# A change to a kernel

A Trainium2 kernel in Tile for eight cores. Each change is traced through the code before it is run; then its result is given, and at the end why.

## The inputs

From the reference program:

~~~python
D_MODEL = 1024
BATCH = 1
SEQ = 512
DEPTH = 1
N_META = 16
BLOCK = 128
N_PAD = BLOCK - N_META
EPS = 1e-6
N_BRANCH = 4
SB_DIM = 64
SB_HEADS = D_MODEL // 128
SB_W = SB_HEADS * SB_DIM
RET_QK = 64
RET_V = 128
RET_HEADS = D_MODEL // 256
RET_QK_W = RET_HEADS * RET_QK
RET_V_W = RET_HEADS * RET_V
RW_DIM = 64
RW_HEADS = D_MODEL // 128
RW_W = RW_HEADS * RW_DIM
RW_W_LORA = 64
RW_A_LORA = 64
RW_V_LORA = 32
RW_G_LORA = 128
RW_IN = 3 * RW_W + RW_W_LORA + RW_A_LORA + RW_G_LORA
RW_LN_EPS = 64e-5
SW_DIM = 64
SW_QH = D_MODEL // 128
SW_KVH = SW_QH // 4
SW_G = SW_QH // SW_KVH
SW_Q_W = SW_QH * SW_DIM
SW_KV_W = SW_KVH * SW_DIM
WINDOW = 128
D_FF = 4 * D_MODEL
IN_SIZES = (SB_W, SB_W, SB_W,
            RET_QK_W, RET_QK_W, RET_V_W, RET_V_W,
            RW_IN,
            SW_Q_W, SW_KV_W, SW_KV_W,
            N_BRANCH * D_MODEL)
N_IN = 3 * SB_W + 2 * RET_QK_W + 2 * RET_V_W + RW_IN + SW_Q_W + 2 * SW_KV_W + N_BRANCH * D_MODEL
~~~

The reference program's inputs, by name, type and shape, before any split over the cores:

~~~text
x: bfloat16 [1, 512, 1024]
meta: bfloat16 [16, 1024]
norm1_g: bfloat16 [1, 1024]
w_in: bfloat16 [1, 1024, 9728]
rw_mu: bfloat16 [1, 1792]
rw_w0: bfloat16 [1, 512]
rw_w2: bfloat16 [1, 64, 512]
rw_a0: bfloat16 [1, 512]
rw_a2: bfloat16 [1, 64, 512]
rw_g2: bfloat16 [1, 128, 512]
rw_kk: bfloat16 [1, 512]
rw_ka: bfloat16 [1, 512]
rw_rk: bfloat16 [1, 8, 64]
rw_ln_g: bfloat16 [1, 512]
rw_ln_b: bfloat16 [1, 512]
rw_v0: bfloat16 [0, 512]
rw_v1: bfloat16 [0, 1024, 32]
rw_v2: bfloat16 [0, 32, 512]
sw_qn_g: bfloat16 [1, 64]
sw_kn_g: bfloat16 [1, 64]
sw_sink: bfloat16 [1, 8]
p_sb: bfloat16 [1, 512, 1024]
p_ret: bfloat16 [1, 512, 1024]
p_rw: bfloat16 [1, 512, 1024]
p_sw: bfloat16 [1, 512, 1024]
w_o: bfloat16 [1, 1024, 1024]
norm2_g: bfloat16 [1, 1024]
w_up: bfloat16 [1, 1024, 4096]
w_down: bfloat16 [1, 4096, 1024]
~~~

## The kernel

This version passes the check below.

~~~python
from contextlib import contextmanager
import numpy as np
import ml_dtypes
import concourse.bass as bass
import concourse.tile as tile
from concourse import mybir
BF = mybir.dt.bfloat16
F32 = mybir.dt.float32
U16 = mybir.dt.uint16
A = mybir.AluOpType
AF = mybir.ActivationFunctionType
AX = mybir.AxisListType
ALL8 = ("core_a", "core_b", "hbm")
GROUPS = [list(range(8))]
C0 = -0.5 * float(np.exp(-0.5))
NEG = -1.0e30
def input_shard_spec():
    last = (None, None, ALL8)
    vec = (None, ALL8)
    return {
        "rw_w0": vec, "rw_a0": vec, "rw_kk": vec, "rw_ka": vec, "rw_ln_g": vec, "rw_ln_b": vec,
        "rw_w2": last, "rw_a2": last, "rw_g2": last, "rw_rk": (None, ALL8, None),
        "sw_sink": vec,
        "p_sb": last, "p_ret": last, "p_rw": last, "p_sw": last,
        "w_up": last, "w_down": last,
    }
def _tables():
    bf = ml_dtypes.bfloat16
    s = np.arange(128)[:, None]
    t = np.arange(128)[None, :]
    ident = np.eye(128, dtype=np.float32)
    strict = (s < t).astype(np.float32)
    incl = (s <= t).astype(np.float32)
    cb = np.concatenate([ident, -strict, incl, strict, incl], axis=1).astype(bf)
    lev = []
    for l in range(7):
        b = 1 << l
        same = (s // (2 * b)) == (t // (2 * b))
        lev.append((same & (s % (2 * b) < b) & (t % (2 * b) >= b)))
    cm = np.zeros((128, 7, 2, 64), np.uint16)
    for l in range(7):
        b = 1 << l
        hi = (np.arange(128) // b) % 2 == 1
        cm[:, l, 0] = lev[l].T[:, ~hi]
        cm[:, l, 1] = lev[l][:, hi]
    cm = cm.reshape(128, -1)
    bias = np.full((8, 128, 384), NEG, np.float32)
    p = np.arange(128)[:, None]
    j = np.arange(128)[None, :]
    for h in range(8):
        sl = 2.0 ** (-8.0 * (h + 1) / 8)
        bias[h, :, 0:128] = np.where(p - j >= 0, -sl * (p - j), NEG)
        bias[h, :, 240:256] = 0.0
        bias[h, :, 256:384] = np.where(p + 128 - j < 128, -sl * (p + 128 - j), NEG)
    tm = np.zeros((128, 2, 129), np.float32)
    tt = np.arange(129)[None, :]
    tm[:, 1] = (s < tt).astype(np.float32) - (s < 64).astype(np.float32)
    tm[:, 0] = tm[:, 1] * (s >= 112)
    dec = np.zeros((8, 2, 528), np.float64)
    i = np.arange(528) - 264
    for c in range(8):
        g = np.log(1.0 - 2.0 ** (-5.0 - (c // 2)))
        dec[c, 0] = np.exp(g * i)
        dec[c, 1] = np.exp(-g * i) * 0.125
    return cb, cm, ident, bias, dec.astype(np.float32), tm.reshape(128, 258)
def build(tc, ins, outs, dbg=None):
    nc = tc.nc
    cb_np, cm_np, id_np, bias_np, dec_np, tm_np = _tables()
    d_cb = nc.inline_tensor(cb_np, name="t_cb")
    d_cm = nc.inline_tensor(cm_np, name="t_cm")
    d_id = nc.inline_tensor(id_np, name="t_id")
    d_bias = nc.inline_tensor(bias_np, name="t_bias")
    d_dec = nc.inline_tensor(dec_np, name="t_dec")
    d_tm = nc.inline_tensor(tm_np, name="t_tm")
    d_cs = nc.inline_tensor(tm_np.sum(0, keepdims=True).astype(ml_dtypes.bfloat16), name="t_cs")
    pid = nc.sync.partition_id()
    with tc.sbuf_pool(name="sb", bufs=1) as P, tc.psum_pool(name="ps", bufs=1) as PP:
        def sb(shape, dt, name, tag=None, bufs=1):
            return P.tile(shape, dt, name=name, tag=tag or name, bufs=bufs)
        cnt = [0]
        def pair(tag="B"):
            return bank(tag=tag + "0"), bank(tag=tag + "1")
        def bank(dt=F32, tag="bank"):
            cnt[0] += 1
            return PP.tile([128, 512] if dt == F32 else [128, 1024], dt, name=f"pk{cnt[0]}", tag=tag, bufs=2 if tag == "bank" else 1)
        turn = [0]
        def any_bank(dt=F32):
            turn[0] += 1
            return bank(dt, ("bank", "mix", "B0", "B1", "bank", "rwk", "A0", "A1")[turn[0] % 8])
        pinned = [False]
        last = [None]
        def behind(ins, prev):
            tc.add_manual_dep(ins.ins, prev.ins.name, mybir.DependencyInfo(mybir.DependencyClass.NoSync, mybir.DependencyReason.DATA), reason="order")
        def pin(ins):
            if pinned[0]:
                if last[0] is not None:
                    behind(ins, last[0])
                last[0] = ins
            return ins
        def mm(out, lhsT, rhs, start=True, stop=True):
            return pin(nc.tensor.matmul(out, lhsT, rhs, start=start, stop=stop))
        def tp(out, in_, idn):
            return pin(nc.tensor.transpose(out, in_, idn))
        @contextmanager
        def later(n=3000):
            was = pinned[0]
            pinned[0] = False
            with tc.high_priority(offset=-n):
                yield
            pinned[0] = was
        dma = nc.sync.dma_start
        onesb = sb([128, 1], BF, "onesb")
        nc.vector.memset(onesb[:], 1.0)
        warm = sb([128, 1], BF, "warm")
        nc.scalar.activation(warm[:], onesb[:], AF.Tanh)
        wz = sb([128, 512], BF, "wz")
        nc.vector.memset(wz[:], 0.0)
        pwz = bank(tag="mix")
        for i in range(18):
            nc.tensor.matmul(pwz[:], wz[:, 0:128], wz[:], start=True, stop=True)
        X = sb([128, 4, 1024], BF, "X")
        FR = sb([128, 4, 1024], BF, "FR")
        XM = sb([128, 1024], BF, "XM")
        nc.vector.memset(XM[:], 0.0)
        xr = ins["x"][0].rearrange("(b p) d -> p b d", p=128)
        g1b = FR[:, 2]
        dma(X[:, 0], xr[:, 0])
        dma(XM[112:128, :], ins["meta"][:, :])
        nc.scalar.dma_start(g1b, ins["norm1_g"][0].partition_broadcast(128))
        dma(X[:, 1], xr[:, 1])
        CB = sb([128, 640], BF, "CB")
        ident = CB[:, 0:128]
        mask4 = CB[:, 128:640]
        nc.scalar.dma_start(ident, d_cb[:, 0:128])
        dma(X[:, 2], xr[:, 2])
        dma(X[:, 3], xr[:, 3])
        wi = ins["w_in"][0].rearrange("(k p) n -> p k n", p=128)
        WZ = sb([128, 8, 640], BF, "WZ")
        WT = sb([128, 8, 512], BF, "WT")
        WG = sb([128, 8, 4, 128], BF, "WG")
        WV2 = sb([128, 8, 64], BF, "WV2")
        def wseg(dst, off):
            dma(dst, wi[:, :, bass.ds(off, dst.shape[-1])])
        PV = sb([128, 16], BF, "PV")
        PL = sb([128, 16], BF, "PL")
        PF = sb([128, 16], F32, "PF")
        nc.vector.memset(PV[:], 0.0)
        nc.vector.memset(PL[:], 0.0)
        mu = ins["rw_mu"][0]
        def pcol(q, t, c, lo, hi, src):
            q(t[lo:hi, c:c + 1], src.unsqueeze(1))
        sd = nc.scalar.dma_start
        gp = nc.gpsimd.dma_start
        W2X = sb([65, 64], BF, "W2X")
        A2X = sb([128, 64], BF, "A2X")
        pcol(gp, PV, 1, 0, 128, mu[1536:1664])
        pcol(gp, PV, 4, 0, 64, ins["rw_a0"][0])
        pcol(gp, PV, 5, 0, 64, ins["rw_kk"][0])
        pcol(gp, PV, 6, 0, 64, ins["rw_ka"][0])
        sd(W2X[0:64, :], ins["rw_w2"][0])
        sd(W2X[64:65, :], ins["rw_w0"][:, :])
        sd(A2X[64:128, :], ins["rw_a2"][0])
        dma(WZ[:, :, 128:384], wi[:, :, 4608:4864])
        pcol(dma, PV, 0, 0, 64, mu[bass.ds(pid * 64, 64)])
        pcol(dma, PV, 0, 64, 128, mu[bass.ds(pid * 64 + 512, 64)])
        wseg(WZ[:, :, 0:64], pid * 64 + 3072)
        wseg(WZ[:, :, 64:128], pid * 64 + 3584)
        TM = sb([128, 2, 129], F32, "TM")
        dma(TM[:], d_tm[:, :].rearrange("p (a t) -> p a t", a=2))
        CSX = sb([65, 2, 129], BF, "CSX")
        dma(CSX[64:65], d_cs[:, :].rearrange("p (a t) -> p a t", a=2))
        dma(mask4, d_cb[:, 128:640])
        wseg(WT[:, :, 448:512], pid * 64 + 4096)
        BR = sb([128, 6, 64], BF, "BR")
        dma(BR[:, 0], mu[bass.ds(pid * 64 + 1024, 64)].partition_broadcast(128))
        CM = sb([128, 7, 2, 64], U16, "CM")
        dma(CM[:], d_cm[:, :].rearrange("p (l a t) -> p l a t", l=7, a=2))
        wseg(WT[:, :, 0:64], pid * 64 + 1024)
        wseg(WT[:, :, 64:128], (pid // 4) * 64 + 5504)
        wseg(WT[:, :, 128:192], pid * 64 + 2048)
        wseg(WT[:, :, 192:256], (pid // 2) * 128 + (1 - pid % 2) * 64 + 2048)
        wseg(WT[:, :, 256:320], pid * 64 + 2560)
        wseg(WT[:, :, 320:384], pid * 64 + 4864)
        wseg(WT[:, :, 384:448], (pid // 4) * 64 + 5376)
        wseg(WZ[:, :, 512:576], pid * 64)
        wseg(WZ[:, :, 576:640], pid * 64 + 512)
        wseg(WZ[:, :, 384:448], (pid // 2) * 64 + 1536)
        wseg(WZ[:, :, 448:512], (pid // 2) * 64 + 1792)
        DEC = sb([128, 528], F32, "DEC")
        for q in range(2):
            dma(DEC[64 * q:64 * q + 64, :], d_dec[bass.ds(pid, 1), q, :][0].partition_broadcast(64))
        SWB = sb([128, 384], F32, "SWB")
        dma(SWB[:], d_bias[bass.ds(pid, 1), :, :][0])
        IDF = sb([128, 128], F32, "IDF")
        dma(IDF[:], d_id[:, :])
        for b in range(4):
            wseg(WG[:, :, b], pid * 128 + 5632 + 1024 * b)
        PW = sb([128, 2, 8, 128], BF, "PW")
        for p0, j0, n in ((0, 0, "p_sb"), (64, 0, "p_ret"), (64, 1, "p_rw"), (0, 1, "p_sw")):
            dma(PW[p0:p0 + 64, j0], ins[n][0].rearrange("(r p) n -> p r n", p=64))
        XO = sb([64, 1024], BF, "XO")
        dma(XO[:], ins["x"][0, bass.ds(pid * 64, 64), :])
        WU = sb([128, 8, 512], BF, "WU")
        dma(WU[:], ins["w_up"][0].rearrange("(k p) n -> p k n", p=128))
        WD = sb([128, 32, 128], BF, "WD")
        dma(WD[:], ins["w_down"][0].rearrange("(k p) n -> p k n", p=128))
        PM = sb([128, 8], F32, "PM")
        mh = sb([128, 16], F32, "mh")
        nc.gpsimd.memset(mh[:], -0.5)
        hT = sb([128, 8, 641], BF, "hT")
        nc.gpsimd.memset(hT[:, :, 0:113], 0.0)
        th = sb([65, 640], BF, "th")
        nc.gpsimd.memset(th[:], 0.0)
        nc.gpsimd.memset(th[64:65, :], 1.0)
        ssx = sb([128, 5], F32, "ssx")
        junk = FR[:, 3]
        rsx = sb([128, 5], F32, "rsx")
        pinned[0] = True
        hc = {}
        pza = zt_ps = None
        hi_ = {}
        def h_stat(c):
            src = XM[:] if c == 0 else X[:, c - 1]
            nc.scalar.activation(junk, src, AF.Square, accum_out=ssx[:, c:c + 1])
            v = nc.vector.tensor_scalar(out=ssx[:, c:c + 1], in0=ssx[:, c:c + 1], scalar1=1.0 / 1024, scalar2=1e-6, op0=A.mult, op1=A.add)
            if c > 1:
                behind(v, hi_[c - 2])
            return nc.gpsimd.tensor_tensor(out=rsx[:, c:c + 1], in0=ssx[:, c:c + 1], in1=mh[:, 0:1], op=A.pow)
        def h_block(c):
            src = XM[:] if c == 0 else X[:, c - 1]
            H = FR[:, c % 2]
            hi_[c] = nc.vector.scalar_tensor_tensor(out=H, in0=src, scalar=rsx[:, c:c + 1], in1=g1b, op0=A.mult, op1=A.mult)
            pt = bank(BF)
            for k in range(8):
                tp(pt[:, k * 128:(k + 1) * 128], H[:, k * 128:(k + 1) * 128], ident)
            pv = pt[:].rearrange("p (k t) -> p k t", k=8)
            if c == 0:
                behind(nc.vector.tensor_copy(hT[:, :, 113:129], pv[:, :, 112:128]), hi_[0])
            else:
                nc.scalar.copy(hT[:, :, 1 + 128 * c:129 + 128 * c], pv)
        def z_block(ps, col, c):
            main, meta = ps
            o = meta[:, 0:16] if c == 0 else main[:, 128 * c - 128:128 * c]
            lo, hi = (113, 129) if c == 0 else (128 * c + 1, 128 * c + 129)
            for k in range(8):
                mm(o, WZ[:, k, col:col + 128], hT[:, k, lo:hi], start=(k == 0), stop=(k == 7))
        pwa = pair("A")
        prk = pair("B")
        h_stat(0)
        for c in range(5):
            if c < 4:
                lastpow = h_stat(c + 1)
            h_block(c)
            if c > 0:
                z_block(pwa, 128, c - 1)
                z_block(prk, 0, c - 1)
        lasth = hi_[4]
        z_block(pwa, 128, 4)
        z_block(prk, 0, 4)
        with tc.issue_after(lastpow.ins):
            pcol(gp, PL, 0, 0, 128, mu[1664:1792])
            pcol(gp, PL, 1, 0, 64, ins["rw_rk"][0, 0])
            gp(BR[:, 1], ins["rw_ln_g"][0].partition_broadcast(128))
            gp(BR[:, 2], ins["rw_ln_b"][0].partition_broadcast(128))
            gp(BR[:, 3], ins["sw_qn_g"][0].partition_broadcast(128))
            gp(BR[:, 4], ins["sw_kn_g"][0].partition_broadcast(128))
            gp(BR[:, 5, 0:1], ins["sw_sink"][0].partition_broadcast(128))
            G2 = sb([128, 64], BF, "G2")
            gp(G2[:], ins["rw_g2"][0])
            N2 = sb([128, 8], BF, "N2")
            gp(N2[:], ins["norm2_g"][0].rearrange("(k p) -> p k", p=128))
            onesf = sb([128, 528], F32, "onesf")
            nc.gpsimd.memset(onesf[:], 1.0)
            KR = sb([64, 5, 2, 128], BF, "KR")
            BK = sb([64, 5, 2, 128], BF, "BK")
            sqk = sb([64, 640], BF, "sqk")
            rkp = sb([64, 640], BF, "rkp")
            for tt in (KR, BK):
                nc.gpsimd.memset(tt[:, 0, :, 0:112], 0.0)
            nc.gpsimd.memset(sqk[:, 0:112], 0.0)
            nc.gpsimd.memset(rkp[:, 0:112], 0.0)
            T = sb([128, 5, 128], BF, "T")
            TT = sb([128, 5, 128], BF, "TT")
            XS = sb([128, 5, 128], BF, "XS")
            nc.gpsimd.memset(XS[:], 0.0)
            for tt in (T, TT):
                nc.gpsimd.tensor_copy(tt[:], ident.unsqueeze(1).to_broadcast([128, 5, 128]))
        def shift_mix(ps, m, m1, out):
            main, meta = ps
            t = sb([128, 528], F32, f"smt{cnt[0]}", "smt", 2)
            nc.scalar.activation(t[:, 0:16], meta[:, 0:16], AF.Identity, scale=m1)
            nc.scalar.activation(t[:, 16:528], main[:], AF.Identity, scale=m1)
            nc.vector.tensor_copy(out[:, 0:1], t[:, 0:1])
            nc.vector.scalar_tensor_tensor(out=out[:, 1:17], in0=meta[:, 0:16], scalar=m, in1=t[:, 1:17], op0=A.mult, op1=A.add)
            nc.vector.scalar_tensor_tensor(out=out[:, 17:528], in0=main[:, 0:511], scalar=m, in1=t[:, 17:528], op0=A.mult, op1=A.add)
        with tc.issue_after(lasth.ins):
            nc.vector.tensor_copy(PF[:], PV[:])
            nc.vector.tensor_scalar(out=PM[:, 0:3], in0=PF[:, 0:3], scalar1=-1.0, scalar2=1.0, op0=A.mult, op1=A.add)
            nc.vector.tensor_scalar(out=PM[:, 3:5], in0=PF[:, 3:5], scalar1=0.5, scalar2=None, op0=A.mult)
            nc.vector.tensor_scalar(out=PM[:, 5:6], in0=PF[:, 6:7], scalar1=0.5, scalar2=None, op0=A.mult)
            nc.vector.tensor_scalar(out=PM[:, 6:7], in0=PF[:, 6:7], scalar1=-0.5, scalar2=1.0, op0=A.mult, op1=A.add)
            wv2f = sb([128, 64], BF, "wv2f")
            WV1 = sb([128, 8, 64], BF, "WV1")
            nc.vector.tensor_scalar(out=wv2f[:], in0=BR[:, 0], scalar1=-1.0, scalar2=1.0, op0=A.mult, op1=A.add)
            nc.vector.tensor_tensor(out=WV2[:], in0=WT[:, :, 448:512], in1=BR[:, 0].unsqueeze(1).to_broadcast([128, 8, 64]), op=A.mult)
            nc.vector.tensor_tensor(out=WV1[:], in0=WT[:, :, 448:512], in1=wv2f[:].unsqueeze(1).to_broadcast([128, 8, 64]), op=A.mult)
        VR = sb([128, 5, 64], BF, "VR")
        V4 = sb([128, 5, 256], BF, "V4")
        QK = sb([128, 5, 128], F32, "QK")
        sbg = sb([128, 4, 64], BF, "sbg")
        tbg = sb([128, 4, 64], F32, "tbg")
        GT = sb([128, 4, 512], BF, "GT")
        YT = sb([128, 2, 512], BF, "YT")
        YP = ((0, 0), (64, 0), (64, 1), (0, 1))
        def flip(src, bidx, tag="mix"):
            pt = bank(BF, tag)
            for i in range(4):
                tp(pt[0:64, i * 128:i * 128 + 128], src[:, i], ident)
            p0, j0 = YP[bidx]
            nc.scalar.copy(YT[p0:p0 + 64, j0], pt[0:64, 0:512])
        def rv():
            pv_ = bank()
            for c in range(5):
                for k in range(8):
                    mm(pv_[:, c * 64:c * 64 + 64], hT[:, k, 1 + c * 128:129 + c * 128], WV1[:, k], start=(k == 0), stop=False)
                    if k % 4 == 3:
                        yield
                for k in range(8):
                    mm(pv_[:, c * 64:c * 64 + 64], hT[:, k, c * 128:128 + c * 128], WV2[:, k], start=False, stop=(k == 7))
                    if k % 4 == 3:
                        yield
            nc.scalar.copy(VR[:], pv_[:, 0:320].rearrange("p (c e) -> p c e", c=5))
        def zt(ps, col):
            main, meta = ps
            for k in range(8):
                mm(meta[:, 0:16], WZ[:, k, col:col + 128], hT[:, k, 113:129], start=(k == 0), stop=(k == 7))
            yield
            for k in range(8):
                mm(main[:], WZ[:, k, col:col + 128], hT[:, k, 129:641], start=(k == 0), stop=(k == 7))
                yield
        def tok(c):
            pw = bank()
            for k in range(8):
                mm(pw[:, 0:448], hT[:, k, 1 + c * 128:129 + c * 128], WT[:, k, 0:448], start=(k == 0), stop=(k == 7))
                yield
            nc.scalar.copy(V4[:, c], pw[:, 0:256])
            nc.scalar.copy(QK[:, c], pw[:, 320:448])
            if c > 0:
                nc.scalar.activation(tbg[:, c - 1], pw[:, 256:320], AF.Tanh, scale=0.5)
                nc.vector.scalar_tensor_tensor(out=sbg[:, c - 1], in0=tbg[:, c - 1], scalar=1.0, in1=pw[:, 256:320], op0=A.add, op1=A.mult)
        def gate(b):
            pz = bank(tag="A" + str(b % 2))
            for k in range(8):
                mm(pz[:], WG[:, k, b], hT[:, k, 129:641], start=(k == 0), stop=(k == 7))
                yield
            nc.scalar.activation(GT[:, b], pz[:], AF.Tanh, scale=0.5)
        cgd = sb([128, 528], BF, "cgd")
        sg = sb([128, 528], BF, "sg")
        PLF = sb([128, 4], F32, "PLF")
        lg = sb([128, 4, 64], F32, "lg")
        qb = sb([128, 4, 64], F32, "qb")
        def rw_gate():
            ps = pair()
            yield from zt(ps, 256)
            with later(500):
                behind(nc.vector.tensor_copy(PLF[:, 0:1], PL[:, 0:1]), mark[0])
                behind(nc.vector.tensor_scalar(out=PLF[:, 1:2], in0=PL[:, 0:1], scalar1=-1.0, scalar2=1.0, op0=A.mult, op1=A.add), mark[0])
                shift_mix(ps, PLF[:, 0:1], PLF[:, 1:2], cgd)
                nc.scalar.activation(cgd[:], cgd[:], AF.Tanh, scale=0.5)
                nc.gpsimd.tensor_scalar(out=sg[:], in0=cgd[:], scalar1=0.5, scalar2=0.5, op0=A.mult, op1=A.add)
                nc.gpsimd.tensor_tensor(out=rkp[:, 112:640], in0=cr, in1=kp[:], op=A.mult)
                pgt = bank(tag="mix")
                for i in range(4):
                    mm(pgt[:, i * 64:i * 64 + 64], sg[:, 16 + i * 128:144 + i * 128], G2[:])
                for c in range(1, 5):
                    mm(pgt[:, 256 + c:257 + c], rkp[:, c * 128:(c + 1) * 128], PL[0:64, 1:2])
                bon = sb([128, 4], F32, "bon")
                nc.vector.tensor_copy(bon[:], pgt[:, 257:261])
                pgv = pgt[:, 0:256].rearrange("p (c e) -> p c e", c=4)
                for i in range(4):
                    nc.vector.scalar_tensor_tensor(out=qb[:, i], in0=VR[:, i + 1], scalar=bon[:, i:i + 1], in1=BR[:, 2], op0=A.mult, op1=A.add)
                nc.vector.tensor_tensor(out=lg[:], in0=pgv, in1=BR[:, 1].unsqueeze(1).to_broadcast([128, 4, 64]), op=A.mult)
                nc.vector.tensor_tensor(out=qb[:], in0=pgv, in1=qb[:], op=A.mult)
        qT = sb([64, 640], BF, "sbq")
        kT = sb([64, 640], BF, "sbk")
        SBT = sb([128, 2, 1281], F32, "SBT")
        Am = [sb([128, 640], BF, f"sba{i}") for i in range(2)]
        AT = [sb([128, 640], BF, f"sbt{i}") for i in range(2)]
        def sb_block(i):
            n = 128 * (i + 1)
            w, s, a, at = SBT[:, i % 2, 0:640], SBT[:, i % 2, 640:1281], Am[i % 2], AT[i % 2]
            if i < 2:
                nc.gpsimd.memset(a[:, 0:112], 0.0)
            ps, pm = pair()
            mm(pm[:, 0:16], qT[:, 128 + 128 * i:256 + 128 * i], kT[:, 112:128])
            mm(ps[:, 0:n], qT[:, 128 + 128 * i:256 + 128 * i], kT[:, 128:128 + n])
            nc.scalar.activation(w[:, 112:128], pm[:, 0:16], AF.Tanh, scale=0.0625)
            nc.scalar.activation(w[:, 128:128 + n], ps[:, 0:n], AF.Tanh, scale=0.0625)
            nc.gpsimd.affine_select(out=w[:, n:128 + n], in_=w[:, n:128 + n], pattern=[[-1, 128]], compare_op=A.is_gt, fill=-1.0, base=0, channel_multiplier=1)
            nc.gpsimd.tensor_scalar(out=w[:, 112:128 + n], in0=w[:, 112:128 + n], scalar1=-0.5, scalar2=0.5, op0=A.mult, op1=A.add)
            nc.gpsimd.memset(s[:, 128 + n:129 + n], 1.0)
            nc.vector.tensor_tensor_scan(out=s[:, 127 + n:111:-1], data0=w[:, 127 + n:111:-1], data1=onesf[:, 0:16 + n], initial=1.0, op0=A.mult, op1=A.mult)
            nc.gpsimd.tensor_tensor(out=a[:, 112:128 + n], in0=s[:, 113:129 + n], in1=s[:, 112:128 + n], op=A.subtract)
            pt = bank(BF, "mix")
            for j in range(i + 2):
                tp(pt[:, j * 128:j * 128 + 128], a[:, j * 128:j * 128 + 128], ident)
            nc.scalar.copy(at[:, 0:128 + n], pt[:, 0:128 + n])
            po = bank(tag="mix")
            for j in range(i + 2):
                mm(po[0:64, 0:128], V4[:, j, 0:64], at[:, j * 128:j * 128 + 128], start=(j == 0), stop=(j == i + 1))
            nc.scalar.copy(YT[0:64, 0, i * 128:i * 128 + 128], po[0:64, 0:128])
        rqk = sb([128, 528], BF, "rqk")
        rkk = sb([64, 528], BF, "rkk")
        RP = sb([128, 5, 512], BF, "RP")
        kpad = sb([64, 128], BF, "kpad")
        ssr = sb([128, 4], F32, "ssr")
        jk2 = sb([128, 128], BF, "jk2")
        YRE = sb([128, 4, 64], BF, "YRE")
        def retention():
            nc.gpsimd.memset(RP[:, 0], 0.0)
            nc.gpsimd.memset(kpad[:], 0.0)
            nc.gpsimd.tensor_copy(kpad[:, 112:128], rkk[:, 0:16])
            for c in range(5):
                q0 = max(c - 1, 0) * 128
                pp_ = bank(tag="A" + str(c % 2))
                lhs = kpad[:] if c == 0 else rkk[:, 16 + (c - 1) * 128:16 + c * 128]
                mm(pp_[:, q0:512], lhs, rqk[0:64, 16 + q0:528])
                if c == 0:
                    nc.scalar.copy(RP[:, 0], pp_[:])
                else:
                    nc.vector.tensor_tensor(out=RP[:, c, q0:q0 + 128], in0=pp_[:, q0:q0 + 128], in1=mask4[:, 128:256], op=A.mult)
                    if c < 4:
                        nc.scalar.copy(RP[:, c, q0 + 128:512], pp_[:, q0 + 128:512])
            pro = bank(tag="rwk")
            for i in range(4):
                for c in range(i + 2):
                    mm(pro[:, i * 128:i * 128 + 128], RP[:, c, i * 128:i * 128 + 128], V4[:, c, 128:256], start=(c == 0), stop=(c == i + 1))
            for i in range(4):
                nc.scalar.activation(jk2[:], pro[:, i * 128:i * 128 + 128], AF.Square, accum_out=ssr[:, i:i + 1])
            nc.vector.tensor_scalar(out=ssr[:], in0=ssr[:], scalar1=4.0 / 128, scalar2=4e-6, op0=A.mult, op1=A.add)
            nc.gpsimd.tensor_tensor(out=ssr[:], in0=ssr[:], in1=mh[:, 0:4], op=A.pow)
            for i in range(4):
                nc.vector.scalar_tensor_tensor(out=YRE[:, i], in0=pro[:, i * 128:i * 128 + 64], scalar=ssr[:, i:i + 1], in1=sbg[:, i], op0=A.mult, op1=A.mult)
            flip(YRE, 1, "rwk")
        qks = sb([128, 10, 64], F32, "qks")
        rqk10 = sb([128, 10], F32, "rqk10")
        gqk = sb([128, 64], F32, "gqk")
        sq_ = sb([64, 640], F32, "swq")
        sk_ = sb([64, 640], F32, "swk")
        sm = sb([128, 4, 4], F32, "sm")
        sink32 = sb([128, 1], F32, "sink32")
        L = [sb([128, 384], F32, f"swl{i}") for i in range(4)]
        PN = [sb([128, 384], BF, f"swp{i}") for i in range(4)]
        PT = [sb([128, 384], BF, f"swt{i}") for i in range(2)]
        YSW = sb([128, 4, 64], BF, "YSW")
        def sw_norm():
            qk10 = QK[:].rearrange("p c (a e) -> p (c a) e", a=2)
            nc.gpsimd.tensor_copy(sink32[:], BR[:, 5, 0:1])
            nc.gpsimd.tensor_tensor(out=gqk[:], in0=BR[:, 3], in1=BR[:, 4], op=A.mult)
            nc.gpsimd.tensor_tensor(out=qks[:], in0=qk10, in1=qk10, op=A.mult)
            nc.vector.tensor_reduce(out=rqk10[:], in_=qks[:], axis=AX.X, op=A.add)
            nc.vector.tensor_scalar(out=rqk10[:], in0=rqk10[:], scalar1=1.0 / 64, scalar2=1e-6, op0=A.mult, op1=A.add)
            nc.gpsimd.tensor_tensor(out=rqk10[:], in0=rqk10[:], in1=mh[:, 0:10], op=A.pow)
            nc.vector.tensor_tensor(out=qk10, in0=qk10, in1=rqk10[:].unsqueeze(2).to_broadcast([128, 10, 64]), op=A.mult)
            nc.vector.scalar_tensor_tensor(out=QK[:, :, 64:128], in0=QK[:, :, 64:128], scalar=0.125, in1=gqk[:].unsqueeze(1).to_broadcast([128, 5, 64]), op0=A.mult, op1=A.mult)
            pt, pt4 = bank(), bank()
            for c in range(4):
                tp(pt[:, c * 128:c * 128 + 128], QK[:, c], IDF[:])
            tp(pt4[:, 0:128], QK[:, 4], IDF[:])
            nc.scalar.copy(sq_[:, 0:512], pt[0:64, :])
            nc.vector.tensor_copy(sk_[:, 0:512], pt[64:128, :])
            nc.scalar.copy(sq_[:, 512:640], pt4[0:64, 0:128])
            nc.vector.tensor_copy(sk_[:, 512:640], pt4[64:128, 0:128])
        def sw_blocks(i):
            return [i + 1, 0] + ([i] if i else [])
        def sw_logits(g):
            for i in (2 * g, 2 * g + 1):
                blocks = sw_blocks(i)
                n = 128 * len(blocks)
                ps = bank()
                for j, c in enumerate(blocks):
                    mm(ps[:, j * 128:j * 128 + 128], sq_[:, 128 * (i + 1):128 * (i + 2)], sk_[:, c * 128:c * 128 + 128])
                nc.vector.tensor_tensor(out=L[i][:, 0:n], in0=ps[:, 0:n], in1=SWB[:, 0:n], op=A.add)
                nc.vector.tensor_reduce(out=sm[:, 0, i:i + 1], in_=L[i][:, 0:n], axis=AX.X, op=A.max)
            gs = slice(2 * g, 2 * g + 2)
            nc.vector.tensor_scalar(out=sm[:, 1, gs], in0=sm[:, 0, gs], scalar1=sink32[:], scalar2=-1.0, op0=A.max, op1=A.mult)
            for i in (2 * g, 2 * g + 1):
                n = 128 * len(sw_blocks(i))
                nc.scalar.activation(PN[i][:, 0:n], L[i][:, 0:n], AF.Exp, bias=sm[:, 1, i:i + 1], accum_out=sm[:, 2, i:i + 1])
            nc.scalar.activation(sm[:, 3, gs], sm[:, 1, gs], AF.Exp, bias=sink32[:])
        def sw_out():
            nc.vector.tensor_tensor(out=sm[:, 2], in0=sm[:, 2], in1=sm[:, 3], op=A.add)
            nc.vector.reciprocal(sm[:, 2], sm[:, 2])
            pso = bank(tag="B0")
            for i in range(4):
                blocks = sw_blocks(i)
                n = 128 * len(blocks)
                pt = bank(BF)
                for j in range(len(blocks)):
                    tp(pt[:, j * 128:j * 128 + 128], PN[i][:, j * 128:j * 128 + 128], ident)
                nc.vector.tensor_copy(PT[i % 2][:, 0:n], pt[:, 0:n])
                for j, c in enumerate(blocks):
                    mm(pso[:, i * 64:i * 64 + 64], PT[i % 2][:, j * 128:j * 128 + 128], V4[:, c, 64:128], start=(j == 0), stop=(j == len(blocks) - 1))
            mark[0] = nc.vector.tensor_tensor(out=YSW[:], in0=pso[:, 0:256].rearrange("p (c e) -> p c e", c=4), in1=sm[:, 2].unsqueeze(2).to_broadcast([128, 4, 64]), op=A.mult)
            flip(YSW, 3, "B1")
        def filler():
            yield from rv()
            yield from rw_gate()
            yield from tok(0)
            yield from tok(1)
            ps = pair()
            yield from zt(ps, 512)
            nc.scalar.copy(kT[:, 112:128], ps[1][64:128, 0:16])
            nc.vector.tensor_copy(qT[:, 128:640], ps[0][0:64, :])
            nc.scalar.copy(kT[:, 128:640], ps[0][64:128, :])
            with later():
                sb_block(0)
            yield from tok(2)
            with later():
                sb_block(1)
            yield from tok(3)
            with later():
                sb_block(2)
            yield from tok(4)
            with later():
                sb_block(3)
            assert rw_done[0]
            with later():
                sw_norm()
                sw_logits(0)
                sw_logits(1)
                sw_out()
            ps = pair("A")
            yield from zt(ps, 384)
            with later():
                nc.vector.tensor_tensor(out=rqk[:, 0:16], in0=ps[1][:, 0:16], in1=DEC[:, 0:16], op=A.mult)
                nc.vector.tensor_tensor(out=rqk[:, 16:528], in0=ps[0][:], in1=DEC[:, 16:528], op=A.mult)
                nc.vector.tensor_copy(rkk[:], rqk[64:128, :])
                retention()
            with later(6000):
                for b in range(4):
                    for _ in gate(b):
                        pass
        rw_done = [False]
        F = filler()
        FI = (1, 2)
        mark = [lasth]
        def fill(n):
            for _ in range(n):
                next(F, None)
        cwa = sb([128, 528], BF, "cwa")
        shift_mix(pwa, PF[:, 1:2], PM[:, 1:2], cwa)
        nc.scalar.activation(th[0:64, 112:640], cwa[0:64, :], AF.Tanh)
        fill(12)
        pw0 = bank(tag="rwk")
        for c in range(5):
            mm(pw0[:, c * 64:c * 64 + 64], th[:, c * 128:c * 128 + 128], W2X[:])
        ts1 = sb([128, 5, 64], F32, "ts1")
        tsf = ts1[:].rearrange("p c e -> p (c e)")
        nc.scalar.activation(tsf, pw0[:, 0:320], AF.Tanh, scale=0.5)
        crk = sb([128, 528], BF, "crk")
        shift_mix(prk, PF[:, 0:1], PM[:, 0:1], crk)
        ck = sb([64, 528], BF, "ck")
        ckk = sb([64, 528], BF, "ckk")
        cr = crk[0:64, :]
        nc.vector.tensor_copy(ck[:], crk[64:128, :])
        nc.vector.tensor_scalar(out=ckk[:], in0=ck[:], scalar1=PF[0:64, 5:6], scalar2=None, op0=A.mult)
        ta = sb([64, 528], BF, "ta")
        ps, pm = pair()
        mm(pm[0:64, 0:16], A2X[64:128, :], cwa[64:128, 0:16])
        mm(ps[0:64, :], A2X[64:128, :], cwa[64:128, 16:528])
        nc.scalar.activation(ta[:, 0:16], pm[0:64, 0:16], AF.Tanh, bias=PM[0:64, 4:5], scale=0.5)
        nc.scalar.activation(ta[:, 16:528], ps[0:64, :], AF.Tanh, bias=PM[0:64, 4:5], scale=0.5)
        fill(4)
        E = sb([64, 6, 129], BF, "E")
        Ei = sb([64, 6, 129], BF, "Ei")
        pD = pair("A")
        for c in range(5):
            o = pD[c // 3][0:64, (c % 3) * 129:(c % 3) * 129 + 129]
            mm(o, th[64:65, 0:64], CSX[64:65, min(c, 1)], start=True, stop=False)
            mm(o, ts1[:, c], TM[:, min(c, 1)], start=False, stop=True)
        for g, n in ((0, 3), (1, 2)):
            for ee, sc in ((E, C0), (Ei, -C0)):
                nc.scalar.activation(ee[:, 3 * g:3 * g + n].rearrange("p c t -> p (c t)"), pD[g][0:64, 0:n * 129], AF.Exp, scale=sc)
        Fc = sb([64, 4], F32, "Fc")
        kka = sb([64, 528], BF, "kka")
        mk = sb([64, 528], BF, "mk")
        kp = sb([64, 528], BF, "kp")
        nc.gpsimd.tensor_tensor(out=sqk[:, 112:640], in0=ckk[:], in1=ckk[:], op=A.mult)
        nc.vector.tensor_scalar(out=mk[:], in0=ta[:], scalar1=PM[0:64, 5:6], scalar2=PM[0:64, 6:7], op0=A.mult, op1=A.add)
        nc.vector.tensor_tensor(out=kp[:], in0=ck[:], in1=mk[:], op=A.mult)
        nc.vector.scalar_tensor_tensor(out=kka[:], in0=ta[:], scalar=1.0, in1=ckk[:], op0=A.add, op1=A.mult)
        fill(8)
        pn = bank(tag="rwk")
        for c in range(5):
            mm(pn[:, c:c + 1], sqk[:, c * 128:(c + 1) * 128], onesb[0:64, :])
        n2 = sb([128, 5], F32, "n2")
        nc.vector.tensor_scalar(out=n2[:], in0=pn[:, 0:5], scalar1=1e-24, scalar2=2.0, op0=A.max, op1=A.mult)
        nc.vector.reciprocal(n2[:], n2[:])
        def segs(dst, src, j, e, sh):
            yield dst[:, 0, j, 112:128], src[:, 0:16], e[:, 0, 112 + sh:128 + sh]
            for c in (1, 3):
                yield dst[:, c:c + 2, j, :], src[:, c * 128 - 112:c * 128 + 144].rearrange("p (c t) -> p c t", c=2), e[:, c:c + 2, sh:128 + sh]
        plan = [list(segs(KR, ckk, 0, E, 0)), list(segs(BK, kka, 0, Ei, 1)), list(segs(KR, cr, 1, E, 1)), list(segs(BK, kp, 1, Ei, 1))]
        for gi in (1, 0, 2):
            for pl in plan:
                o, a, e = pl[gi]
                mark[0] = nc.vector.tensor_tensor(out=o, in0=a, in1=e, op=A.mult)
        fill(3)
        QS = sb([128, 5, 512], BF, "QS")
        QR = sb([128, 5, 256], BF, "QR")
        for c, tag in ((1, "A0"), (2, "A1"), (0, "rwk"), (3, "A0"), (4, "A1")):
            pq = bank(tag=tag)
            fill(1)
            rhs = KR[:, c].rearrange("p a t -> p (a t)")
            mm(pq[:, 0:256], BK[:, c, 0], rhs)
            mm(pq[:, 256:512], BK[:, c, 1], rhs)
            nc.vector.scalar_tensor_tensor(out=QS[:, c, 0:256], in0=pq[:, 0:256], scalar=n2[:, c:c + 1], in1=mask4[:, 0:256], op0=A.mult, op1=A.mult)
            nc.scalar.copy(QR[:, c], pq[:, 256:512])
            with later(300):
                nc.gpsimd.tensor_tensor(out=QS[:, c, 256:512], in0=QR[:, c], in1=mask4[:, 256:512], op=A.mult)
        nc.vector.tensor_tensor(out=Fc[:].unsqueeze(2), in0=E[:, 0:4, 128:129], in1=Ei[:, 1:5, 0:1], op=A.mult)
        KT = sb([128, 5, 64], BF, "KTk")
        BT = sb([128, 5, 64], BF, "BTk")
        RH = sb([128, 5, 128], BF, "RH")
        def key_rows():
            ptk = bank(BF)
            for c in range(5):
                tp(ptk[:, c * 192:c * 192 + 64], KR[:, c, 0], ident[0:64, 0:64])
                tp(ptk[:, c * 192 + 64:c * 192 + 128], BK[:, c, 1], ident[0:64, 0:64])
                tp(ptk[:, c * 192 + 128:c * 192 + 192], BK[:, c, 0], ident[0:64, 0:64])
            pv3 = ptk[:, 0:960].rearrange("p (c j e) -> p c j e", c=5, j=3)
            nc.scalar.copy(RH[:, :, 0:64], pv3[:, :, 0])
            nc.scalar.copy(KT[:], pv3[:, :, 1])
            nc.vector.tensor_tensor(out=BT[:], in0=pv3[:, :, 2], in1=n2[:].unsqueeze(2).to_broadcast([128, 5, 64]), op=A.mult)
        def value_rows():
            pbv = bank()
            for c in range(5):
                mm(pbv[:, c * 64:c * 64 + 64], QS[:, c, 256:384], VR[:, c])
            nc.scalar.copy(RH[:, :, 64:128], pbv[:, 0:320].rearrange("p (c e) -> p c e", c=5))
        pinv = pair("A")
        pit = bank(tag="rwk")
        for lv in range(7):
            b = 1 << lv
            def half(ap, hi):
                return ap.rearrange("p c (n two b) -> p c n two b", two=2, b=b)[:, :, :, hi]
            def cols(ap):
                return ap.rearrange("p (c n b) -> p c n b", n=64 // b, b=b)
            g_ = []
            for gi, cs in enumerate(((0, 1, 2), (3, 4))):
                n = len(cs)
                c0, c1 = cs[0], cs[-1] + 1
                px = pinv[gi][:, 0:64 * n]
                pyt = pit[:, 192 * gi:192 * gi + 64 * n]
                th_, tth, xsh = half(T[:, c0:c1], 0), half(TT[:, c0:c1], 1), half(XS[:, c0:c1], 0)
                g_.append((cs, px, pyt, th_, tth, xsh))
                for i, c in enumerate(cs):
                    mm(px[:, i * 64:i * 64 + 64], QS[:, c, 0:128], th_[:, i])
                nc.scalar.copy(xsh, cols(px))
            fill(FI[0])
            if lv == 1:
                key_rows()
            if lv == 4:
                value_rows()
            for cs, px, pyt, th_, tth, xsh in g_:
                for i, c in enumerate(cs):
                    mm(px[:, i * 64:i * 64 + 64], TT[:, c], xsh[:, i])
                for i, c in enumerate(cs):
                    mm(pyt[:, i * 64:i * 64 + 64], XS[:, c], tth[:, i])
            for k in range(2):
                for cs, px, pyt, th_, tth, xsh in g_:
                    mk_ = CM[:, lv, k].rearrange("p (n b) -> p n b", b=b).unsqueeze(1).to_broadcast([128, len(cs), 64 // b, b])
                    mark[0] = nc.vector.copy_predicated((th_, tth)[k], mk_, cols((px, pyt)[k]))
            fill(FI[1])
        UN = sb([128, 5, 128], BF, "UN")
        pu = pair("A")
        for c in range(5):
            mm(pu[c // 4][:, (c % 4) * 128:(c % 4) * 128 + 128], TT[:, c], RH[:, c])
        nc.scalar.activation(UN[:, 0:4], pu[0][:].rearrange("p (c e) -> p c e", c=4), AF.Identity, scale=-1.0)
        nc.scalar.activation(UN[:, 4], pu[1][:, 0:128], AF.Identity, scale=-1.0)
        fill(3)
        RTP = sb([64, 4, 128], BF, "RTP")
        PHT = sb([64, 3, 64], BF, "PHT")
        GS = sb([64, 4, 64], BF, "GS")
        pph = bank(tag="rwk")
        for i in range(3):
            c = i + 1
            mm(pph[0:64, i * 64:i * 64 + 64], UN[:, c, 0:64], BT[:, c])
        nc.vector.tensor_tensor(out=PHT[:], in0=pph[0:64, 0:192].rearrange("p (c e) -> p c e", c=3), in1=ident[0:64, 0:64].unsqueeze(1).to_broadcast([64, 3, 64]), op=A.add)
        pr = bank(tag="A0")
        def state(c):
            o = bank(tag="A1" if c % 2 == 0 else "rwk")[0:64, 0:64]
            if c > 0:
                mm(o, PHT[:, c - 1], GS[:, c - 1], start=True, stop=False)
            mm(o, KT[:, c], VR[:, c], start=(c == 0), stop=False)
            mm(o, BT[:, c], UN[:, c, 64:128], start=False, stop=True)
            nc.vector.tensor_scalar(out=GS[:, c], in0=o, scalar1=Fc[:, c:c + 1], scalar2=None, op0=A.mult)
        state(0)
        for i in range(4):
            c = i + 1
            mm(pr[0:64, i * 128:i * 128 + 128], UN[:, c, 0:64], QS[:, c, 128:256], start=True, stop=False)
            mm(pr[0:64, i * 128:i * 128 + 128], ident[0:64, 0:64], KR[:, c, 1], start=False, stop=True)
        nc.scalar.copy(RTP[:], pr[0:64, 0:512].rearrange("p (c e) -> p c e", c=4))
        for c in range(1, 4):
            state(c)
            fill(2)
        YRW = sb([128, 4, 64], BF, "YRW")
        yn = sb([128, 4, 64], F32, "yn")
        bst = sb([128, 4, 6], F32, "bst")
        bag = sb([128, 4, 2], F32, "bag")
        py = bank(tag="rwk")
        for i in range(4):
            c = i + 1
            ysl = py[:, i * 64:i * 64 + 64]
            mm(ysl, RTP[:, i], GS[:, i], start=True, stop=False)
            mm(ysl, QS[:, c, 384:512], VR[:, c], start=False, stop=False)
            mm(ysl, QS[:, c, 128:256], UN[:, c, 64:128], start=False, stop=True)
        rst = sb([128, 4], F32, "rst")
        for i in range(4):
            nc.vector.bn_stats(bst[:, i], py[:, i * 64:i * 64 + 64])
        for i in range(4):
            nc.vector.bn_aggr(bag[:, i], bst[:, i])
        nc.vector.tensor_scalar(out=rst[:].unsqueeze(2), in0=bag[:, :, 1:2], scalar1=64e-5, scalar2=None, op0=A.add)
        nc.gpsimd.tensor_tensor(out=rst[:], in0=rst[:], in1=mh[:, 0:4], op=A.pow)
        fill(12)
        pinned[0] = False
        for i in range(4):
            nc.vector.scalar_tensor_tensor(out=yn[:, i], in0=py[:, i * 64:i * 64 + 64], scalar=bag[:, i, 0:1], in1=lg[:, i], op0=A.subtract, op1=A.mult)
        for i in range(4):
            nc.vector.scalar_tensor_tensor(out=YRW[:, i], in0=yn[:, i], scalar=rst[:, i:i + 1], in1=qb[:, i], op0=A.mult, op1=A.add)
        flip(YRW, 2, "rwk")
        rw_done[0] = True
        fill(1000)
        def gather(cc, q, dst, src, pat="R p f -> S p R f"):
            r = cc.sems[q]
            cc.wait_inc(r, cc.remote_dma_broadcast_einops(dst, src, remote_sem=r, repeat=pat), acquire=[dst])
        def a2a(cc, q, dst, src):
            r = cc.sems[q]
            cc.wait_inc(r, cc.remote_dma_broadcast_einops(dst, src, remote_sem=r, rearrange="R p S f -> S p R f"), acquire=[dst])
        YG = [sb([128, 8, 512], BF, "YG0", "X"), sb([128, 8, 512], BF, "YG1", "WT")]
        with tc.collective(replica_groups=GROUPS, shared_outs=[YG[0][:], YG[1][:]], sems=3) as cc:
            gather(cc, 0, YG[1][64:128], YT[64:128, 1])
            gather(cc, 1, YG[0][:], YT[:, 0])
            gather(cc, 2, YG[1][0:64], YT[0:64, 1])
        acc = sb([128, 512], BF, "acc", "swq")
        gm = sb([128, 512], BF, "gm", "swk")
        mT = sb([128, 512], BF, "mT")
        order = (2, 0, 1, 3)
        for b in order:
            pp_ = any_bank()
            for r in range(8):
                p0, j0 = YP[b]
                mm(pp_[:], PW[p0:p0 + 64, j0, r], YG[j0][p0:p0 + 64, r], start=(r == 0), stop=(r == 7))
            dst = acc if b == order[0] else gm
            nc.vector.scalar_tensor_tensor(out=dst[:], in0=GT[:, b], scalar=1.0, in1=pp_[:], op0=A.add, op1=A.mult)
            if b == order[3]:
                nc.vector.tensor_tensor(out=mT[:], in0=acc[:], in1=gm[:], op=A.add)
            elif b != order[0]:
                nc.vector.tensor_tensor(out=acc[:], in0=acc[:], in1=gm[:], op=A.add)
        WO = [sb([128, 4, 1024], BF, f"WO{i}", t) for i, t in enumerate(("FR", "WZ"))]
        for i in range(2):
            dma(WO[i][:], ins["w_o"][0].rearrange("(k p) n -> p k n", p=128)[:, 4 * i:4 * i + 4])
        pinned[0] = True
        last[0] = None
        def keep_warm(n):
            for i in range(n):
                mm(any_bank()[:], wz[:, 0:128], wz[:])
        keep_warm(8)
        MG = sb([128, 8, 64], BF, "MG")
        XX = sb([128, 2, 8, 4, 64], BF, "XX", "SBT")
        with tc.collective(replica_groups=GROUPS, shared_outs=[MG[:], XX[:]], sems=3) as cc:
            a2a(cc, 0, MG[:], mT[:].rearrange("p (s f) -> p s f", s=8))
            N2F = sb([128, 8], F32, "N2F")
            behind(nc.vector.tensor_copy(N2F[:], N2[:]), mark[0])
            for k in range(8):
                behind(nc.vector.tensor_scalar(out=WU[:, k], in0=WU[:, k], scalar1=N2F[:, k:k + 1], scalar2=None, op0=A.mult), mark[0])
            XTO = sb([128, 512], BF, "XTO")
            ptx = any_bank(BF)
            for m in range(8):
                tp(ptx[:, m * 64:m * 64 + 64], XO[:, m * 128:m * 128 + 128], ident[0:64, 0:64])
            nc.scalar.copy(XTO[:], ptx[:, 0:512])
            X2T = sb([128, 512], BF, "X2T")
            for hf in range(2):
                po_ = any_bank()
                for m in range(4):
                    for k in range(8):
                        d0 = (hf * 4 + m) * 128
                        mm(po_[:, m * 64:m * 64 + 64], WO[k // 4][:, k % 4, d0:d0 + 128], MG[:, k], start=(k == 0), stop=(k == 7))
                hs = slice(hf * 256, hf * 256 + 256)
                nc.vector.scalar_tensor_tensor(out=X2T[:, hs], in0=po_[:, 0:256], scalar=0.5, in1=XTO[:, hs], op0=A.mult, op1=A.add)
                gather(cc, 1 + hf, XX[:, hf].rearrange("p r m t -> p r (m t)"), X2T[:, hs])
        U = sb([128, 4, 512], BF, "U", "RP")
        rl = sb([128, 4, 512], BF, "rl", "QS")
        UG = [sb([128, 8, 512], BF, f"UG{f}", t) for f, t in enumerate(("X", "WT", "WG", "hT"))]
        OGt = sb([128, 4, 8, 128], BF, "OGt", "WZ")
        OS = sb([128, 4, 128], BF, "OS")
        with tc.collective(replica_groups=GROUPS, shared_outs=[g[:] for g in UG] + [OGt[:]], sems=8) as cc:
            keep_warm(6)
            pus = [any_bank() for f in range(4)]
            for hf, f in ((0, 0), (0, 1), (1, 0), (1, 1), (0, 2), (1, 2), (0, 3), (1, 3)):
                for m in range(4):
                    k = hf * 4 + m
                    mm(pus[f][:], WU[:, k, f * 128:f * 128 + 128], XX[:, hf, :, m], start=(k == 0), stop=(k == 7))
                if hf:
                    nc.scalar.activation(rl[:, f], pus[f][:], AF.Relu)
                    nc.vector.tensor_tensor(out=U[:, f], in0=rl[:, f], in1=rl[:, f], op=A.mult)
                    gather(cc, f, UG[f][:], U[:, f])
            SQX = sb([128, 2, 4, 512], BF, "SQX", "FR")
            sqv = [SQX[:, hf].rearrange("p m (r t) -> p r m t", r=8) for hf in range(2)]
            nc.scalar.activation(sqv[0], XX[:, 0], AF.Square)
            nc.vector.tensor_tensor(out=sqv[1], in0=XX[:, 1], in1=XX[:, 1], op=A.mult)
            XW = sb([128, 512], BF, "XW")
            dma(XW[:].rearrange("p (a r b t) -> p a r b t", a=1, r=8, b=1), XX[:, bass.ds(pid // 4, 1), :, bass.ds(pid % 4, 1), :])
            r2 = sb([128, 4], F32, "r2")
            x2t = sb([128, 4, 128], F32, "x2t")
            pd = [any_bank() for i in range(4)]
            def down(f, i):
                for r in range(8):
                    mm(pd[i][:, 0:128], UG[f][:, r, i * 128:i * 128 + 128], WD[:, 4 * r + f], start=(f == 0 and r == 0), stop=(f == 3 and r == 7))
            for i in range(4):
                down(0, i)
            pss = any_bank()
            for i in range(4):
                for k in range(8):
                    mm(pss[:, i:i + 1], SQX[:, k // 4, k % 4, i * 128:i * 128 + 128], onesb[:], start=(k == 0), stop=(k == 7))
            nc.vector.tensor_scalar(out=r2[:], in0=pss[:, 0:4], scalar1=1.0 / 1024, scalar2=1e-6, op0=A.mult, op1=A.add)
            nc.vector.reciprocal(r2[:], r2[:])
            ptx = any_bank(BF)
            for i in range(4):
                tp(ptx[:, i * 128:i * 128 + 128], XW[:, i * 128:i * 128 + 128], ident)
            nc.scalar.copy(x2t[:].rearrange("p i f -> p (i f)"), ptx[:, 0:512])
            for i in range(4):
                down(1, i)
            for i in range(4):
                down(2, i)
                down(3, i)
                nc.vector.scalar_tensor_tensor(out=OS[:, i], in0=pd[i][:, 0:128], scalar=r2[:, i:i + 1], in1=x2t[:, i], op0=A.mult, op1=A.add)
                gather(cc, 4 + i, OGt[:, i], OS[:, i])
                dma(outs[0][0, i * 128:i * 128 + 128, :].rearrange("p (r f) -> p r f", r=8), OGt[:, i])
        if dbg:
            for nm, t in (("YT", YT), ("mT", mT), ("x2t", x2t), ("T", T), ("QS", QS), ("UN", UN), ("GS", GS), ("VR", VR), ("KR", KR), ("BK", BK), ("hT", hT), ("YRW", YRW), ("X2T", X2T)):
                if nm in dbg:
                    nc.sync.dma_start(dbg[nm], t[:])
def kernel(tc, ins, outs):
    build(tc, ins, outs)
~~~

## The check

Each version is built for the chip and then run in the instruction-level simulator with its race detector on. The run must end, and the outputs must be finite and agree with the reference within bounds. A version can fail by a data race, a semaphore race, a deadlock, NaN or inf, wrong values, a read of memory that it has not written, or a refusal by the build. The simulator fills memory that was never written with NaN and refuses most reads of bytes that still belong to an earlier tile. Tile gives a tile its slot at its first write; tiles of one tag take their slots in the order in which the code first writes them, while other ready work may be reordered; a deadlock over slots is found when the kernel is built.

## Change 1, to the kernel above

~~~diff
--- before.py
+++ after.py
@@ -746,6 +746,8 @@
         gm = sb([128, 512], BF, "gm", "swk")
         mT = sb([128, 512], BF, "mT")
         order = (2, 0, 1, 3)
+        pinned[0] = True
+        last[0] = None
         for b in order:
             pp_ = any_bank()
             for r in range(8):
@@ -760,8 +762,6 @@
         WO = [sb([128, 4, 1024], BF, f"WO{i}", t) for i, t in enumerate(("FR", "WZ"))]
         for i in range(2):
             dma(WO[i][:], ins["w_o"][0].rearrange("(k p) n -> p k n", p=128)[:, 4 * i:4 * i + 4])
-        pinned[0] = True
-        last[0] = None
         def keep_warm(n):
             for i in range(n):
                 mm(any_bank()[:], wz[:, 0:128], wz[:])
@@ -790,21 +790,27 @@
                 nc.vector.scalar_tensor_tensor(out=X2T[:, hs], in0=po_[:, 0:256], scalar=0.5, in1=XTO[:, hs], op0=A.mult, op1=A.add)
                 gather(cc, 1 + hf, XX[:, hf].rearrange("p r m t -> p r (m t)"), X2T[:, hs])
         U = sb([128, 4, 512], BF, "U", "RP")
-        rl = sb([128, 4, 512], BF, "rl", "QS")
-        UG = [sb([128, 8, 512], BF, f"UG{f}", t) for f, t in enumerate(("X", "WT", "WG", "hT"))]
+        rl = sb([128, 2, 512], BF, "rl", "QS")
+        UG = [sb([128, 8, 512], BF, f"UG{f}", t) for f, t in enumerate(("X", "WT", "WG"))]
+        UH = sb([128, 2, 8, 256], BF, "UH", "hT")
+        UG += [UH[:, 0], UH[:, 1]]
         OGt = sb([128, 4, 8, 128], BF, "OGt", "WZ")
         OS = sb([128, 4, 128], BF, "OS")
-        with tc.collective(replica_groups=GROUPS, shared_outs=[g[:] for g in UG] + [OGt[:]], sems=8) as cc:
+        with tc.collective(replica_groups=GROUPS, shared_outs=[g[:] for g in UG[0:3]] + [UH[:], OGt[:]], sems=9) as cc:
             keep_warm(6)
             pus = [any_bank() for f in range(4)]
-            for hf, f in ((0, 0), (0, 1), (1, 0), (1, 1), (0, 2), (1, 2), (0, 3), (1, 3)):
+            for hf, f in ((0, 0), (1, 0), (0, 1), (1, 1), (0, 2), (1, 2), (0, 3), (1, 3)):
                 for m in range(4):
                     k = hf * 4 + m
                     mm(pus[f][:], WU[:, k, f * 128:f * 128 + 128], XX[:, hf, :, m], start=(k == 0), stop=(k == 7))
                 if hf:
-                    nc.scalar.activation(rl[:, f], pus[f][:], AF.Relu)
-                    nc.vector.tensor_tensor(out=U[:, f], in0=rl[:, f], in1=rl[:, f], op=A.mult)
-                    gather(cc, f, UG[f][:], U[:, f])
+                    nc.scalar.activation(rl[:, f % 2], pus[f][:], AF.Relu)
+                    nc.vector.tensor_tensor(out=U[:, f], in0=rl[:, f % 2], in1=rl[:, f % 2], op=A.mult)
+                    if f < 3:
+                        gather(cc, f, UG[f][:], U[:, f])
+                    else:
+                        for th_ in range(2):
+                            gather(cc, 3 + th_, UG[3 + th_][:], U[:, 3, th_ * 256:th_ * 256 + 256])
             SQX = sb([128, 2, 4, 512], BF, "SQX", "FR")
             sqv = [SQX[:, hf].rearrange("p m (r t) -> p r m t", r=8) for hf in range(2)]
             nc.scalar.activation(sqv[0], XX[:, 0], AF.Square)
@@ -816,7 +822,7 @@
             pd = [any_bank() for i in range(4)]
             def down(f, i):
                 for r in range(8):
-                    mm(pd[i][:, 0:128], UG[f][:, r, i * 128:i * 128 + 128], WD[:, 4 * r + f], start=(f == 0 and r == 0), stop=(f == 3 and r == 7))
+                    mm(pd[i][:, 0:128], (UG[f][:, r, i * 128:i * 128 + 128] if f < 3 else UG[3 + i // 2][:, r, (i % 2) * 128:(i % 2) * 128 + 128]), WD[:, 4 * r + f], start=(f == 0 and r == 0), stop=(f == 3 and r == 7))
             for i in range(4):
                 down(0, i)
             pss = any_bank()
@@ -833,9 +839,11 @@
                 down(1, i)
             for i in range(4):
                 down(2, i)
+            keep_warm(3)
+            for i in range(4):
                 down(3, i)
                 nc.vector.scalar_tensor_tensor(out=OS[:, i], in0=pd[i][:, 0:128], scalar=r2[:, i:i + 1], in1=x2t[:, i], op0=A.mult, op1=A.add)
-                gather(cc, 4 + i, OGt[:, i], OS[:, i])
+                gather(cc, 5 + i, OGt[:, i], OS[:, i])
                 dma(outs[0][0, i * 128:i * 128 + 128, :].rearrange("p (r f) -> p r f", r=8), OGt[:, i])
         if dbg:
             for nm, t in (("YT", YT), ("mT", mT), ("x2t", x2t), ("T", T), ("QS", QS), ("UN", UN), ("GS", GS), ("VR", VR), ("KR", KR), ("BK", BK), ("hT", hT), ("YRW", YRW), ("X2T", X2T)):
~~~

### Trace

1. Hunks in diff order.
 - Hunk 1: `pinned[0] = True` and `last[0] = None` are inserted before `for b in order:`, so the 32 projection matmuls join the pinned TensorE chain. Banks come from `any_bank`.
 - Hunk 2: the same two lines are removed after the `WO` loads.
 - Hunk 3: `rl` shrinks to `[128, 2, 512]` (tag QS). `UG` becomes three tiles plus two halves of a new tile `UH` `[128, 2, 8, 256]` (tag hT). `sems` goes from 8 to 9. The up-projection order changes to one `f` at a time. The gather of `f == 3` splits into two on semaphores 3 and 4.
 - Hunk 4: `down` reads `UG[3 + i // 2]` for `f == 3`.
 - Hunk 5: `down(2, i)` and `down(3, i)` are split into two loops with `keep_warm(3)` between them. Output gathers move to semaphores 5 to 8.

2. Pinning of the projection loop. `mm` goes through `pin`, which calls `behind(ins, last[0])`. The first matmul (b=2, r=0) finds `last[0]` None; each later one, to b=3, r=7, sits behind its predecessor, and `keep_warm(8)` now follows them. Can this close a cycle with earlier work? The chain starts fresh, so no pin edge runs from earlier TensorE work to it. The gates (`later(6000)`) and the flips were traced earlier, unpinned, and never wait for the chain. The inputs are `YG` from the three gathers, whose sources are `YT` rows. Order b=2 (rows 64:128 of j0=1), 0, 1, 3 waits for those arrivals. Nothing upstream reads `pp_`, so this closes.

3. Up-projection, reordered. Visits are (0,0), (1,0), (0,1), (1,1), and so on. For `f=0`, k runs 0..7 with `start` at k=0 and `stop` at k=7 in `pus[0]`; likewise for the others. Each group stays alone in its own bank tile. `XX[:, 1]` is needed earlier than before, but its gather was issued in the previous collective and does not depend on this one. The order is legal.

4. `rl` with two slots. f=0 writes `rl[:, 0]`, f=1 `rl[:, 1]`, f=2 `rl[:, 0]` again. Could f=2's Relu overwrite what f=0's multiply still reads? Both touch the same tile at the same range, ScalarE writing and VectorE reading, and Tile records write-after-read from the access history and emits the wait. It closes.

5. `UH` and the halves. `UG[3] = UH[:, 0]` and `UG[4] = UH[:, 1]`, each `[128, 8, 256]`, and 2·8·256·2 = 8192 bytes per partition fit within the hT slot of 8·641·2 = 10256. Source `U[:, 3, th_*256 : th_*256+256]` is `[128, 256]`, which matches the pattern `"R p f -> S p R f"`. `shared_outs` holds three UG tiles, `UH[:]` and `OGt[:]`. Reads: i=0 takes `UG[3][:, r, 0:128]`, i=1 `128:256`, i=2 `UG[4][:, r, 0:128]`, i=3 `128:256`. Those are tokens 0, 128, 256 and 384, the same tokens as `UG[f][:, r, i*128:...]`. Values are in place.

6. Semaphores. Indices used are 0, 1, 2 for f<3, then 3 and 4 for the halves, then `5 + i` = 5..8. That is nine, all distinct, matching `sems=9`. No index is reused within the block.

7. `keep_warm(3)`. Each trip runs `mm(any_bank()[:], wz[:, 0:128], wz[:])`. Which tags does it draw? `any_bank` increments `turn[0]`, then indexes the tuple: 0 bank, 1 mix, 2 B0, 3 B1, 4 bank, 5 rwk, 6 A0, 7 A1. `bank` has two buffers, every other tag one. Calls counted from the first:
 - projection loop: 1 mix, 2 B0, 3 B1, 4 bank
 - `keep_warm(8)`: 5 rwk, 6 A0, 7 A1, 8 bank, 9 mix, 10 B0, 11 B1, 12 bank
 - first `ptx`: 13 rwk
 - `po_` twice: 14 A0, 15 A1
 - `keep_warm(6)`: 16 bank, 17 mix, 18 B0, 19 B1, 20 bank, 21 rwk
 - `pus`: 22 A0, 23 A1, 24 bank, 25 mix
 - `pd`: 26 B0, 27 B1, 28 bank, 29 rwk
 - `pss`: 30 A0; second `ptx`: 31 A1
 - new `keep_warm(3)`: 32 bank, 33 mix, 34 B0

 Earlier stages call `bank` directly with named tags and leave `turn` at 0, so the count holds.

8. Are those three slots free at that point?
 - Call 32: the two `bank` slots belong to `pus[2]` (24) and `pd[2]` (28). `pus[2]` has its last reader in the Relu of f=2, which precedes, so one slot comes free.
 - Call 33: `mix` belongs to `pus[3]`, last read by the Relu of f=3. That precedes, so it comes free.
 - Call 34: `B0` has one buffer and belongs to `pd[0]` (26). `pd[0]` still has to receive `down(3, 0)`, eight matmuls ending with `stop=(f == 3 and r == 7)`, and then be read by `in0=pd[i][:, 0:128]` with i=0. Its release depends on all accessors, these included.

9. Can `down(3, 0)` run before the third warm matmul, so that B0 is freed? The chain decides. `pinned[0]` has been True since before the projection loop, and no `later()` block comes after it. The third warm matmul therefore becomes `last[0]`, and the first matmul of `down(3, 0)` gets `behind(ins, last[0])`. So `down(3, 0)` comes after warm matmul 34, warm matmul 34 needs the B0 slot, that slot waits for the release of `pd[0]`, and the release waits for `down(3, 0)` and its vector read. This is a cycle with no timing in it.

10. Could the new tile share the slot with `pd[0]` without waiting? `bank` gives `bufs=1` for every tag other than `bank`, and a tile takes its slot at its first write, which is exactly matmul 34. The pool holds no second B0 slot, so the write has to wait for the release. That rules out a silent overwrite of the partial sum.

11. Check against the earlier uses. `keep_warm(6)` (calls 16 to 21) takes slots whose holders, among them the first `ptx` on rwk and the warm banks, were all finished with earlier in the chain. `pss` and the second `ptx` (30, 31) take A0 and A1, left by `pus[0]` and `pus[1]`. Neither meets a live `pd`. After `pd` holds 26..29, only calls 30 to 33 are safe; the eighth step of the rotation comes back to `pd[0]`, and the third added warm matmul is that step.

12. Remaining place: output gathers `5 + i` with the following `dma` of `OGt[:, i]` keep their previous form, each with its own semaphore.

13. Weighing. The regrouped up-projection, the `rl` reuse, the `UH` halves and the semaphore renumbering trace cleanly. The one fault is certain on every schedule: the third `keep_warm(3)` matmul asks for the single B0 slot held by `pd[0]`, whose remaining accumulation is pinned behind that same matmul. The forecast is a slot deadlock, found when the kernel is built, before any value is computed.

Verdict before the run: it deadlocks (chance of passing: 3 in 100).

### Result

The version deadlocked.

~~~text
concourse.bass_interp.DeadlockException: Deadlock detected!
Tile pk122_1750 (needed by I-1751, InstMatmult from kernel.py::101) is waiting for a slot of tag 'B0' of pool 'ps' (bufs=1); all of that tag's slots are held by pk114_1605.
If the tiles on a line above must be live at the same time, raise bufs= for their tag or give some of them another tag.
Core 0, ins I-1752, InstMatmult from kernel.py::101 deadlocked waiting for instruction I-1751, InstMatmult from kernel.py::101 to start in instruction I-1752
Core 0, ins I-1753, InstMatmult from kernel.py::101 deadlocked waiting for instruction I-1752, InstMatmult from kernel.py::101 to start in instruction I-1753
Core 0, ins I-1760, InstTensorScalarPtr from kernel.py::845 deadlocked waiting for instruction I-1759, InstMatmult from kernel.py::101 to complete in instruction I-1760
Core 0, ins I-1761, InstRemoteDMABroadcastHostgenTriggerAnt from kernel.py::736 deadlocked waiting for instruction I-
~~~

## Trying a fix

Steps 8 and 9 found it: `pk122_1750` is the third bank of `keep_warm(3)`, `pk114_1605` is `pd[0]`, and I-1752 to I-1759 are `down(3, 0)`. The repair must keep three warm matmuls off every tag `pd` holds; one `mix` bank does, since `pus[3]` is finished there.

~~~diff
--- before.py
+++ after.py
@@ -840,5 +840,7 @@
             for i in range(4):
                 down(2, i)
-            keep_warm(3)
+            pwm = bank(tag="mix")
+            for i in range(3):
+                mm(pwm[:], wz[:, 0:128], wz[:])
             for i in range(4):
                 down(3, i)
~~~

All three warm matmuls write one tile of tag `mix`, whose last holder `pus[3]` ends with the Relu of f=3, which does not wait for the chain's later part. No later tile asks for B0, so `pd[0]` can finish. Repeated writes to one bank repeat the form of `pwz`. The remaining risk is a fault that the deadlock hid, in the `UH` halves, the nine semaphores or the earlier pinning; the trace of each holds, so it weighs little. Chance of passing: 90 in 100.

The patched version passed the check.

The run confirms that moving the three warm matmuls to one `mix` bank ends the deadlock; the patched version was not run on a chip, and no hunk was tested alone. It cures the fault and gives up only the warm matmuls' separate banks. `keep_warm(2)` would also avoid B0, with one matmul fewer. "off every tag `pd` holds" is too strict: `pd[2]` holds tag `bank`, which has a second slot.

## Why change 1 failed

A tile that asks for a one-buffer tag waits until the tag's holder has had its last use; if that use is ordered behind the asking instruction, no schedule exists. The rule comes from the code, `bufs=2 if tag == "bank" else 1`, and from the message. In the first kernel every `keep_warm` ran before `pd` existed, so no warm draw could meet an open output accumulation.

On a chip. The build stops while the instructions are being ordered, so no program exists and nothing reaches a chip.

The trace in hindsight. Steps 7 to 9 decided it: the rotation count to call 34, B0 held by `pd[0]`, and the pin that puts `down(3, 0)` behind the warm matmul. Step 10's claim that the write must wait rather than overwrite is confirmed by the message. Steps 2 to 6, on the pinned projection, the reordered up-projection, `rl`, `UH` and the nine semaphores, named no fault; the patched version keeps those lines, so its pass supports them together in the simulator, though no run tested them one by one.

To carry over. When a helper that draws banks from a rotating allocator is called between two parts of an open accumulation, count its draws against the length of the rotation (eight entries here, over seven tags): a draw that comes round to a tag whose slots are all held deadlocks if every holder still has a use that is ordered behind the draw's first write. With one buffer, as for B0 here, a single live tile is enough.
